# A change to a kernel

A Trainium2 kernel in raw Bass for eight cores. Each change is traced through the code before it is run; then its result is given, and at the end why.

## The inputs

From the reference program:

~~~python
D_MODEL = 1024
BATCH = 8
SEQ = 2048
DEPTH = 1
MEM_TOKENS = 256
MLSTM_WIDTH = D_MODEL
MLSTM_HEADS = 4
MLSTM_HEAD_DIM = MLSTM_WIDTH // MLSTM_HEADS
MLSTM_CONV = 4
MLSTM_QKV_BLOCK = 4
MLSTM_CHUNK = 64
MOBA_WIDTH = D_MODEL // 2
MOBA_HEADS = 4
MOBA_HEAD_DIM = MOBA_WIDTH // MOBA_HEADS
MOBA_BLOCK = 256
MOBA_TOP_K = 3
MOBA_QUERY_GROUP = 32
MEM_WIDTH = D_MODEL // 2
MEM_HEADS = 4
MEM_HEAD_DIM = MEM_WIDTH // MEM_HEADS
MIX_WIDTH = MLSTM_WIDTH + MOBA_WIDTH + MEM_WIDTH
IN_SPLITS = (MLSTM_WIDTH, MLSTM_WIDTH, MOBA_WIDTH, MOBA_WIDTH, MOBA_WIDTH, MOBA_WIDTH, MEM_WIDTH, MEM_WIDTH)
IN_WIDTH = 2 * MLSTM_WIDTH + 4 * MOBA_WIDTH + 2 * MEM_WIDTH
ROPE_THETA = 10000.0
DEEPNORM_ALPHA = (2 * DEPTH) ** 0.25
DEEPNORM_BETA = (8 * DEPTH) ** -0.25
LN_EPS = 1e-5
def setup_inputs(seed: int = 0) -> dict:
    key = jax.random.key(seed)
    ks = jax.random.split(key, 20)
    f32 = jnp.float32
    nrm = lambda k, shp: jax.random.normal(k, shp, dtype=f32)
    x = nrm(ks[0], (BATCH, SEQ, D_MODEL))
    mem = nrm(ks[1], (BATCH, MEM_TOKENS, D_MODEL))
    positions = jnp.broadcast_to(jnp.arange(SEQ, dtype=jnp.int32)[None, :], (BATCH, SEQ))
    w_in = nrm(ks[2], (D_MODEL, IN_WIDTH)) * D_MODEL ** -0.5
    mlstm_conv_w = nrm(ks[3], (MLSTM_CONV, MLSTM_WIDTH)) * MLSTM_CONV ** -0.5
    mlstm_conv_b = 0.01 * nrm(ks[4], (MLSTM_WIDTH,))
    nblk = MLSTM_WIDTH // MLSTM_QKV_BLOCK
    bshape = (nblk, MLSTM_QKV_BLOCK, MLSTM_QKV_BLOCK)
    mlstm_wq = nrm(ks[5], bshape) * MLSTM_QKV_BLOCK ** -0.5
    mlstm_wk = nrm(ks[6], bshape) * MLSTM_QKV_BLOCK ** -0.5
    mlstm_wv = nrm(ks[7], bshape) * MLSTM_QKV_BLOCK ** -0.5
    mlstm_w_gates = nrm(ks[8], (3 * MLSTM_WIDTH, 2 * MLSTM_HEADS)) * (3 * MLSTM_WIDTH) ** -0.5
    b_i = 0.1 * nrm(ks[9], (MLSTM_HEADS,))
    b_f = jnp.linspace(3.0, 6.0, MLSTM_HEADS, dtype=f32) + 0.01 * nrm(ks[10], (MLSTM_HEADS,))
    mlstm_b_gates = jnp.concatenate([b_i, b_f])
    mlstm_norm_g = 1.0 + 0.02 * nrm(ks[11], (MLSTM_WIDTH,))
    mlstm_skip = 1.0 + 0.02 * nrm(ks[12], (MLSTM_WIDTH,))
    w_mem_kv = nrm(ks[13], (D_MODEL, 2 * MEM_WIDTH)) * D_MODEL ** -0.5
    w_out = nrm(ks[14], (MIX_WIDTH, D_MODEL)) * MIX_WIDTH ** -0.5 * DEEPNORM_BETA
    ln_g = 1.0 + 0.02 * nrm(ks[15], (D_MODEL,))
    ln_b = 0.02 * nrm(ks[16], (D_MODEL,))
    return {'x': x, 'mem': mem, 'positions': positions, 'w_in': w_in,
            'mlstm_conv_w': mlstm_conv_w, 'mlstm_conv_b': mlstm_conv_b,
            'mlstm_wq': mlstm_wq, 'mlstm_wk': mlstm_wk, 'mlstm_wv': mlstm_wv,
            'mlstm_w_gates': mlstm_w_gates, 'mlstm_b_gates': mlstm_b_gates,
            'mlstm_norm_g': mlstm_norm_g, 'mlstm_skip': mlstm_skip,
            'w_mem_kv': w_mem_kv, 'w_out': w_out, 'ln_g': ln_g, 'ln_b': ln_b}
~~~

## The kernel

This version passes the check below. Parts that the changes do not touch are left out, as marked.

~~~python
import numpy as np
from contextlib import ExitStack
import concourse.bass as bass
import concourse.mybir as mybir
from concourse.bass_utils import run_bass_kernel_spmd
F32 = mybir.dt.float32
BF16 = mybir.dt.bfloat16
I32 = mybir.dt.int32
AF = mybir.ActivationFunctionType
ALU = mybir.AluOpType
AX = mybir.AxisListType
P = 128
NT = 2048
DM = 1024
# ... lines 15 to 39 left out
class Psum:
    def __init__(self, nc, es, counts):
# ... lines 42 to 46 left out
        self.uses = [[] for _ in range(8)]
    def turn(self, b, key):
        self.uses[b].append(key)
# ... lines 50 to 53 left out
    def is_full(self, key):
        return self.full[self.of[key]], self.nth[key]
    def is_free(self, key):
        return self.free[self.of[key]], self.nth[key]
# ... lines 58 to 61 left out
class Waits:
# ... lines 63 to 65 left out
    def wait_ge(self, sem, value):
        if self.seen.get(sem.name, 0) < value:
            self.eng.wait_ge(sem, value)
            self.seen[sem.name] = value
def weave(main, fill):
    out = []
    tm = sum(c for c, _ in main)
    tf = sum(c for c, _ in fill)
    m = f = 0.0
    k = 0
    for c, it in main:
        out.append(it)
        m += c
        while k < len(fill) and f * tm < m * tf:
            out.append(fill[k][1])
            f += fill[k][0]
            k += 1
    return out + [it for _, it in fill[k:]]
def make_plan():
    MM = 0.2147
    plan = []
    wl = [("xm", 0, 0), ("xm", 1, 0), ("k", 0, 0), ("v", 0, 0)]
    for j in range(4):
# ... lines 89 to 105 stand in the diff
    def unit(i, u):
        return [(4 * 0.06, ("U", i, u))]
    def xm_conv(j):
        ev = [(0, ("halo", j))] if j else []
        for c in range(9):
            if c < 8:
                ev += tile("xm", c, j)
            if c > 0:
                ev.append((4 * MM, ("conv", c - 1, j)))
        return ev
    def kv(j, cs):
        ev = []
        for c in cs:
            ev += tile("k", c, j) + tile("v", c, j)
        return ev + ([(0, ("kmr", j))] if cs[-1] == 3 else [])
    def gates(j):
        ev = [(16 * 0.06, ("gate", j, ci)) for ci in range(4)] + [(0, ("gl", j))]
        ev += tile("k", 0, j) + [(0.2, ("cum", j))]
        u = 0
        for kind, c in (("v", 0), ("k", 1), ("v", 1)):
            for e in tile(kind, c, j):
                ev.append(e)
                if u < 6 and e[0]:
                    ev += unit(4 * j, u)
                    u += 1
        return ev
    plan += [e for _, e in [(0, ("trv", 0, k)) for k in range(4)] + xm_conv(0) + [(0, ("tra", 0)), (0, ("G",))] + gates(0)]
    N = [(i, h) for i in range(16) for h in range(4)]
    for j in range(4):
        main = []
        for n in range(16):
            m = 16 * j + n
            i, h = N[m]
            main.append((0.2, ("S", i, h)))
            if m >= 1:
                main += [(0.4, ("num",) + N[m - 1])] + ([(0, ("cb",) + N[m - 1])] if N[m - 1][0] < 15 else [])
            if m >= 2:
                main.append((0, ("bn",) + N[m - 2]))
            if i < 15:
                main.append((0.25, ("D", i, h)))
# ... lines 146 to 148 left out
            else:
                main.append((0.5, ("skip", j, h)))
            if j:
                if n == 1:
                    main.append((0, ("st1", j - 1)))
                if 2 <= n < 6:
                    main.append((0, ("hn", j - 1, n - 2)))
                if n == 2:
                    main.append((0, ("st2", j - 1)))
                    main[-2], main[-1] = main[-1], main[-2]
                if 3 <= n < 7:
                    main.append((0.5, ("tr", j - 1, n - 3)))
                if n == 7:
                    main.append((0, ("spill", j - 1)))
        fill = kv(j, (2, 3)) + ([] if j < 3 else [(0, ("trl", 0)), (0, ("ldm",))])
        for c in range(8):
            fill += tile("zm", c, j)
            if j < 3 and c % 2 == 1:
                fill.append((0, ("trv", j + 1, c // 2)))
        fill.append((0, ("ldx", j + 2)))
# ... lines 169 to 175 stand in the diff
    for T in range(4):
        for h in range(4):
            items += [("m", T, h, 0, half) for half in range(2)]
        for h in range(4):
            items += [("w", T, h, n, half) for n in range(2 * T + 1) for half in range(2)]
            items += [("n", T, h, 2 * T + 1, 0)]
    heads = {}
    for idx, it in enumerate(items):
        g = 8 * it[1] + it[2] + (0 if it[0] == "m" else 4)
        heads.setdefault(g, []).append(idx)
    def osl(i):
        ev = []
        for half in range(2):
            for s in range(4):
                ev.append((4 * MM, ("O", i, half, s)))
                if half == 0 and s == 1 and i % 4:
                    ev.append((0, ("ln2", i - 1)))
# ... lines 193 to 199 stand in the diff
        if T == 0:
            main += [(0, ("st1", 3)), (0, ("st2", 3)), (0, ("hn", 3, 0))]
            extra = [[(0.5, ("tr", 3, h))] + ([(0, ("hn", 3, h + 1))] if h < 3 else []) for h in range(4)]
            extra[3] += [(0, ("spill", 3)), (0, ("ldln",)), (0, ("ldwo",)), (0, ("kmb",)), (0, ("ldcat", 0))]
        main += [(0.4, ("sc", idx)), (0.4, ("sc", idx + 1))]
        dens = []
        while idx < end:
            if idx + 2 < end:
                main.append((0.4, ("sc", idx + 2)))
            if dens and dens[0][0] <= idx:
                main.append((0.3, ("ot", dens.pop(0)[1])))
            main.append((0.3, ("pv", idx)))
            if extra:
                main += extra.pop(0)
            it = items[idx]
            g = 8 * T + it[2] + (0 if it[0] == "m" else 4)
            if heads[g][-1] == idx:
                main.append((0, ("on", g)))
                dens.append((idx + 2, g))
# ... lines 219 to 226 stand in the diff
        if T in (1, 2):
            sel = [(0.8, ("sg", T + 1))] + [(0, ("smax", T + 1, k)) for k in range(4)] + [(0, ("spen", T + 1))]
            sel += [(0.3, ("sT", T + 1, h)) for h in range(4)]
        if T > 0:
            o = []
# ... lines 232 to 234 left out
            if sel:
                step = len(o) // (len(sel) + 1)
                o2 = []
                for k in range(len(o)):
                    o2.append(o[k])
                    if k % step == step - 1 and k // step < len(sel):
# ... lines 241 to 254 stand in the diff
        return nc.dram_tensor(name, list(shape), dt, kind="ExternalInput").ap()
    xT_d = din("xT", [DM, NT])
    x_d = din("x", [NT, DM])
    memT_d = din("memT", [DM, 256])
    pos_d = din("pos", [1, NT], I32)
    w_in_d = din("w_in", [DM, INW])
    w_kv_d = din("w_kv", [DM, 1024])
    w_out_d = din("w_out", [2048, DM])
# ... lines 263 to 272 left out
    lng_d = din("ln_g", [1, DM])
    lnb_d = din("ln_b", [1, DM])
    invf_d = din("invf", [P, 1])
    y_d = nc.dram_tensor("y", [NT, DM], F32, kind="ExternalOutput").ap()
    catm_d = nc.dram_tensor("catm_s", [4, P, 8, 512], BF16, kind="Internal").ap()
    trig_d = nc.dram_tensor("trig_s", [4, P, 1024], F32, kind="Internal").ap()
    w_in_v = w_in_d.rearrange("(kc p) n -> p kc n", p=P)
    w_kv_v = w_kv_d.rearrange("(kc p) n -> p kc n", p=P)
# ... lines 281 to 287 stand in the diff
        arena = es.enter_context(nc.sbuf_tensor("arena", [P, ARENA_BYTES // 2], BF16))
        ps = [es.enter_context(nc.psum_tensor("ps%d" % k, [P, 512], F32)) for k in range(8)]
        def view(off, shape, dt=BF16):
            esz = 2 if dt == BF16 else 4
            n = 1
            for s_ in shape[1:]:
                n *= s_
            nbytes = n * esz
            assert off % 4 == 0 and off + nbytes <= ARENA_BYTES, (off, nbytes)
            ap = arena[0:shape[0], off // 2: (off + nbytes) // 2]
            if dt != BF16:
                ap = ap.bitcast(dt)
            if len(shape) == 3:
                ap = ap.rearrange("p (a b) -> p a b", a=shape[1])
            elif len(shape) == 4:
                ap = ap.rearrange("p (a b c) -> p a b c", a=shape[1], b=shape[2])
            return ap
# ... lines 305 to 323 left out
        KA = view(0, [P, 4, NT])
        VA = view(16384, [P, 16, 4 * 130]).rearrange("p k (h d) -> p k h d", h=4)
        WR = [view(33024 + 8192 * s_, [P, 8, 512]) for s_ in range(3)]
# ... lines 327 to 333 left out
        XM = [view(84224 + 8240 * s_, [P, 8, 515]) for s_ in range(2)]
        XC = [view(100704 + 8192 * s_, [P, 8, 512]) for s_ in range(2)]
        CATM = [view(117088 + 8192 * s_, [P, 8, 512]) for s_ in range(2)]
# ... lines 337 to 341 left out
        QT = [view(160176 + 2048 * s_, [P, 8, P]) for s_ in range(2)]
        KH = [view(168368 + 2048 * s_, [P, 8, P]) for s_ in range(2)]
        VU = [view(172464 + 2064 * s_, [P, 4, 258]) for s_ in range(2)]
# ... lines 345 to 347 left out
        WQK, _, WVB = [view(189488 + 2048 * s_, [P, 8, P]) for s_ in range(3)]
# ... lines 349 to 353 left out
        GI = view(o + 1024, [P, 4, 8], F32)
        LF = view(o + 1152, [P, 16], F32)
        ST6 = view(o + 1216, [P, 16, 6], F32)
        MV = [view(o + 1600 + 128 * s_, [P, 16, 2], F32) for s_ in range(2)]
        V2, RSTD, NMR = [view(o + 1856 + 64 * s_, [P, 16], F32) for s_ in range(3)]
        MEMT = view(84224, [P, 8, 256])
# ... lines 360 to 369 stand in the diff
        ST4 = view(159408, [P, 2, 12], F32)
        MV4 = view(159504, [P, 2, 2], F32)
        SC4 = view(159520, [P, 2, 4], F32)
# ... lines 373 to 379 stand in the diff
        SELT = [view(84224, [8, 4, 512]), view(154032, [8, 4, 512])]
        def sig(name, step=1):
            return Sig(nc, es, counts, name, step)
        bank = Psum(nc, es, counts)
        d_small = sig("d_small", 16)
        d_w = [sig("d_w%d" % k, 16) for k in range(3)]
# ... lines 386 to 399 left out
        st, stat_v, stat_a = sig("st"), sig("stat_v"), sig("stat_a")
        hn, tgd, outm = sig("hn"), sig("tgd"), sig("outm")
        km, top, gscore = sig("km"), sig("top"), sig("gscore")
        pv, rdn = sig("pv"), sig("rdn")
        lnv, lna = sig("lnv"), sig("lna")
        sl128 = [slice(i * P, (i + 1) * P) for i in range(16)]
# ... lines 406 to 413 stand in the diff
        def by_act(kind, c):
            return c % 4 != 3 if kind == "xm" else kind in ("qc", "v", "vm") or (kind == "km" and c % 2 == 1)
        def item_head(idx):
            kind, T, h = ITEMS[idx][0:3]
            return 8 * T + h + (0 if kind == "m" else 4)
        def own_parts(idx):
            kind, T, h, n, half = ITEMS[idx]
            if kind == "m":
                return [(half, 0, (0, 1, 2, 3), False)]
            if kind == "n":
                return [(2 * n, 0, (2, 3), True), (2 * n + 1, 256, (3,), True)]
            if n == 2 * T:
                return [(2 * n, 0, (0, 1, 2, 3), True)] if half == 0 else [(2 * n + 1, 128, (1, 2, 3), True)]
            return [(2 * n + half, 0, (0, 1, 2, 3), False)]
# ... lines 428 to 430 left out
        def at_quarter(g, quarter):
            ks = [(idx, kc) for idx in HEADS[g] for kc, _, qs, _ in own_parts(idx) if quarter in qs]
# ... lines 433 to 437 left out
        def uses(ev):
            kind, a = ev[0], ev[1:]
# ... lines 440 to 443 left out
            if kind == "O":
                return [ev[0:3]] if a[2] == 0 else [], [ev[0:3]] if a[2] == 3 else []
            if kind == "G":
                three = [ev, ("M", 0), ("M", 1)]
                return three, three
            if kind == "D":
                both = [ev + (0,), ev + (1,)]
# ... lines 451 to 453 left out
            if kind == "pv":
                g = item_head(a[0])
                own = [("o", g, 0), ("o", g, 1)]
                return own if a[0] == HEADS[g][0] else [], own if a[0] == HEADS[g][-1] else []
            if kind in ("ot", "conv", "cum", "U", "S", "num", "tr", "sg", "sT"):
                return [ev], [ev]
            return [], []
        BANK, ended, going = {}, [-8 + b for b in range(8)], set()
        for n, ev in enumerate(PLAN):
            begins, ends = uses(ev)
# ... lines 464 to 466 left out
            for u in ends:
                going.remove(BANK[u])
                ended[BANK[u]] = n + 0.1 * ends.index(u)
        LAST_M = {T: max(k for k, it in enumerate(ITEMS) if it[0] == "m" and it[1] == T) for T in range(4)}
        LAST_I = {T: max(k for k, it in enumerate(ITEMS) if it[1] == T) for T in range(4)}
        with nc.Block() as block:
            @block.tensor
            def _(pe):
# ... lines 475 to 479 left out
                def project(kind, c, j, s):
# ... lines 481 to 483 left out
                    if s == 0:
                        if g == 0:
                            w.wait_ge(*d_w0[c]["w"])
                        else:
                            w.wait_ge(*d_w[sl][g])
                        if kind in ("km", "vm"):
# ... lines 490 to 495 left out
                    for kc in (2 * s, 2 * s + 1):
                        if kind in ("v", "za", "zc"):
                            mm = pe.matmul(ps[b][:], X[j % 2][:, kc, sl128[c]], WR[sl][:, kc, :], start=kc == 0, stop=kc == 7)
                        elif kind == "km":
                            mm = pe.matmul(ps[b][:, 0:256], WR[sl][:, kc, cs], MEMT[:, kc, :], start=kc == 0, stop=kc == 7)
                        elif kind == "vm":
                            mm = pe.matmul(ps[b][:], MEMT[:, kc, cs], WR[sl][:, kc, :], start=kc == 0, stop=kc == 7)
                        else:
                            mm = pe.matmul(ps[b][:], WR[sl][:, kc, cs], X[xslot(kind, j)[1]][:, kc, :], start=kc == 0, stop=kc == 7)
# ... lines 505 to 524 left out
                def gate(j, ci):
# ... lines 526 to 531 left out
                    for c in range(8):
                        pe.matmul(ps[b][:, 8 * ci:8 * ci + 8], XC[j % 2][:, c, sl128[ci]], GB[:, c, 0:8], start=c == 0, stop=False)
# ... lines 534 to 536 left out
                def cumulate(j):
                    w.wait_ge(*consts["last"])
# ... lines 539 to 543 left out
                def key_weights():
                    w.wait_ge(*d_bdT["wg"])
                    for half in range(2):
                        b = BANK["M", half]
                        acquire(b, ("M", half))
                        for k in range(4):
                            mm = pe.matmul(ps[b][:, sl128[k]], WT32[0][:, 4 * half + k, :], WT32[1][:, 4 * half + k, :], start=True, stop=True)
                        mm.then_inc(*bank.filled(("M", half)))
                def unit(i, u):
# ... lines 553 to 556 left out
                    b = BANK["U", i, u]
                    acquire(b, ("U", i, u))
                    for k in range(4):
                        c = 4 * (u % 2) + k
                        if u < 2:
                            mm = pe.matmul(ps[b][:, sl128[k]], WQK[:, c, :], XC[j % 2][:, c, sl128[ci]], start=True, stop=True)
                        elif u < 4:
                            mm = pe.matmul(ps[b][:, sl128[k]], XM[j % 2][:, c, 3 + ci * P:3 + (ci + 1) * P], WVB[:, c, :], start=True, stop=True)
                        else:
                            mm = pe.matmul(ps[b][:, sl128[k]], XC[j % 2][:, c, sl128[ci]], ident[:], start=True, stop=True)
                    mm.then_inc(*bank.filled(("U", i, u)))
                def m_scores(i, h):
                    w.wait_ge(*bank.is_free(("U", i, h // 2)))
                    b = BANK["S", i, h]
                    acquire(b, ("S", i, h))
                    for dc in range(2):
                        mm = pe.matmul(ps[b][:, 0:P], XC[i // 4 % 2][:, 2 * h + dc, sl128[i % 4]], QT[i % 2][:, 2 * h + dc, :], start=dc == 0, stop=dc == 1)
                    mm.then_inc(*bank.filled(("S", i, h)))
                def m_delta(i, h):
                    w.wait_ge(*bank.is_free(("U", i, 2 + h // 2)))
                    w.wait_ge(*bank.is_free(("U", i, 4 + h // 2)))
# ... lines 578 to 582 left out
                def m_num(i, h):
                    w.wait_ge(*bank.is_free(("U", i, 2 + h // 2)))
# ... lines 585 to 594 left out
                def transposes(j, h):
                    w.wait_ge(*consts["last"])
# ... lines 597 to 604 left out
                def scores(idx):
                    kind, T, h, n, half = ITEMS[idx]
                    b = BANK["s", idx]
                    qa = QA[T % 2]
                    acquire(b, ("s", idx))
# ... lines 610 to 616 stand in the diff
                        w.wait_ge(*rot["k", h, kc // 4])
                        w.wait_ge(*consts["last"])
                        selw = n < 2 * T and T >= 2
                        own = n == 2 * T
                        if T >= 2:
                            w.wait_ge(*bank.is_free(("sT", T, h)))
                        lo = own_parts(idx)[0][1]
                        mm = pe.matmul(ps[b][:, lo:512], KA[:, h, sl128[kc]], qa[:, h, lo:512], start=True, stop=not (selw or own))
# ... lines 625 to 630 left out
                    else:
                        w.wait_ge(*rot["k", h, n // 2])
                        w.wait_ge(*rot["q", h, T])
                        for hf in range(2):
                            lo, hi = 256 * hf, 256 + P * hf
                            pe.matmul(ps[b][:, lo:hi], KA[:, h, sl128[2 * n + hf]], qa[:, h, 256 + P * hf:512], start=True, stop=False)
                            mm = pe.matmul(ps[b][:, lo:lo + P], ident[:], triA[:], start=False, stop=True)
                    mm.then_inc(*bank.filled(("s", idx)))
                def values(idx):
                    kind, T, h, n, half = ITEMS[idx]
                    g = item_head(idx)
                    if idx == HEADS[g][0]:
# ... lines 643 to 646 left out
                    for kc, lo, quarters, _ in own_parts(idx):
                        if kind == "m":
                            w.wait_ge(*bank.is_free(("vm", half, 0)))
                            w.wait_ge(*pads["vm"])
# ... lines 651 to 654 left out
                        for k, quarter in enumerate(quarters):
                            b = BANK["o", g, quarter // 2]
                            o = quarter % 2 * 130
                            first, last = at_quarter(g, quarter)
                            mm = pe.matmul(ps[b][:, o:o + 129], E[:, idx % 4, lo + k * P:lo + (k + 1) * P], v, start=quarter % 2 == 0 and (idx, kc) == first, stop=quarter % 2 == 1 and (idx, kc) == last)
                            if quarter % 2 == 1 and (idx, kc) == last:
                                mm.then_inc(*bank.filled(("o", g, quarter // 2)))
                            elif kc == own_parts(idx)[-1][0] and quarter == 3:
                                mm.then_inc(*pv.inc(idx))
                def turn_out(g):
                    w.wait_ge(*consts["last"])
# ... lines 666 to 668 left out
                    for quarter in range(4):
                        mm = pe.transpose(ps[b][:].bitcast(BF16)[:, sl128[quarter]], ON[:, g % 2, sl128[quarter]], ident[:])
                    mm.then_inc(*bank.filled(("ot", g)))
                def sel_gate(T):
                    b = BANK["sg", T]
                    acquire(b, ("sg", T))
                    w.wait_ge(*km["mean"])
                    for h in range(4):
                        w.wait_ge(*rot["q", h, T])
                        for q4 in range(4):
                            mm = pe.matmul(ps[b][:, (4 * h + q4) * 8:(4 * h + q4 + 1) * 8], QA[T % 2][:, h, sl128[q4]], kmb[:, h, :], start=True, stop=True)
                    mm.then_inc(*bank.filled(("sg", T)))
                def sel_turn(T, h):
# ... lines 682 to 684 left out
                    for q4 in range(4):
                        mm = pe.transpose(ps[b][:].bitcast(BF16)[0:8, sl128[q4]], SELB[:, 4 * h + q4, :], ident[:])
                    mm.then_inc(*bank.filled(("sT", T, h)))
                def output(i, half, s):
                    T = i // 4
                    b = BANK["O", i, half]
                    if s == 0:
                        acquire(b, ("O", i, half))
# ... lines 693 to 695 left out
                    for kc in range(4 * s, 4 * s + 4):
                        src = CATA[T][:, kc, sl128[i % 4]] if kc < 8 else CATHI[T % 2][:, kc - 8, sl128[i % 4]]
                        mm = pe.matmul(ps[b][:], src, WO[:, kc, half * 512:(half + 1) * 512], start=kc == 0, stop=kc == 15)
                    if s == 3:
                        mm.then_inc(*bank.filled(("O", i, half)))
                for ev in PLAN:
                    kind, a = ev[0], ev[1:]
# ... lines 703 to 713 left out
                    elif kind == "U":
# ... lines 715 to 736 left out
            def _(act):
                w = Waits(act)
                def evacuate(kind, c, j):
                    key = (kind, c, j)
                    src = ps[BANK[key]]
                    if kind in ("zm", "za", "zc"):
                        w.wait_ge(*bank.is_full(key))
                        if kind == "zm":
                            dst = CATM[j % 2][:, c, :]
# ... lines 746 to 758 stand in the diff
                        if kind == "xm":
                            dst, src_ = XM[j % 2][:, c, 3:515], src[:]
                            if j >= 2:
                                w.wait_ge(*bank.is_full(("U", 4 * (j - 2) + 3, 3)))
# ... lines 763 to 773 stand in the diff
                            dst, src_ = VM[:, c, :, 0:128], src[:].rearrange("p (h d) -> p h d", h=4)
                        act.copy(dst, src_).then_inc(*bank.freed(key))
                def conv(c, j):
                    w.wait_ge(*bank.is_full(("conv", c, j)))
                    w.wait_ge(*d_small["skip"])
                    if j >= 2:
                        w.wait_ge(*bank.is_free(("tr", j - 2, 3)))
                        w.wait_ge(*bank.is_full(("U", 4 * (j - 2) + 3, 5)))
# ... lines 782 to 787 left out
                def gate_logs(j):
                    w.wait_ge(*bank.is_free(("gate", j)))
                    w.wait_ge(*consts["last"])
# ... lines 791 to 796 left out
                def gate_exps(j):
                    w.wait_ge(*bank.is_free(("cum", j)))
                    if j >= 2:
                        w.wait_ge(*stat_v["v2", j - 2])
                        w.wait_ge(*bank.is_free(("D", 4 * (j - 2) + 3, 3, 1)))
                        w.wait_ge(*bank.is_free(("U", 4 * (j - 2) + 3, 5)))
                    act.activation(out=WX[j % 2], in_=GT, func=AF.Exp).then_inc(*wx.inc(j))
                def unit(i, u):
                    if u < 4:
                        w.wait_ge(*bank.is_full(("U", i, u)))
                        if i >= 2:
                            w.wait_ge(*bank.is_full(("num", i - 2, 3)))
                        if u < 2:
                            dst = QT[i % 2][:, 4 * u:4 * u + 4, :]
                        else:
                            dst = VU[i % 2][:, 2 * (u - 2):2 * (u - 2) + 2, 0:256]
                        src = ps[BANK["U", i, u]][:].rearrange("p (a b) -> p a b", a=dst.shape[1])
                        act.copy(dst, src).then_inc(*bank.freed(("U", i, u)))
                def skip(j, h):
                    w.wait_ge(*bank.is_full(("U", 4 * j + 3, 5)))
# ... lines 817 to 843 left out
                def scores(idx):
                    w.wait_ge(*bank.is_full(("s", idx)))
                    if idx >= 4:
                        gp = item_head(idx - 4)
                        w.wait_ge(*(pv[idx - 4] if idx - 4 != HEADS[gp][-1] else bank.is_full(("o", gp, 1))))
# ... lines 849 to 856 left out
                def sel_turn(T, h):
                    w.wait_ge(*bank.is_full(("sT", T, h)))
                    if T == 2:
                        w.wait_ge(*bank.is_full(("vm", 1, 0)))
                    act.copy(SELT[T % 2][0:8, h, :], ps[BANK["sT", T, h]][:].bitcast(BF16)[0:8, 0:512]).then_inc(*bank.freed(("sT", T, h)))
                def row_root(i):
                    k = i % 2
                    w.wait_ge(*lnv["ag", i])
                    w.wait_ge(*consts["last"])
# ... lines 866 to 868 left out
                for ev in PLAN:
                    kind, a = ev[0], ev[1:]
# ... lines 871 to 880 left out
                    elif kind == "U":
# ... lines 882 to 899 left out
            def _(dve):
                w = Waits(dve)
                rots = []
                def angles(j, part):
                    if part == 0:
# ... lines 905 to 910 left out
                        dve.tensor_scalar(POS, POS, invf[:, 0:1], None, ALU.mult).then_inc(*trig_v.inc("b", j))
# ... lines 912 to 928 left out
                def evacuate(kind, c, j):
                    key = (kind, c, j)
                    src = ps[BANK[key]]
                    if kind in ("q", "k"):
# ... lines 933 to 938 left out
                        rots.append(key)
                        w.wait_ge(*bank.is_full(key))
                        dve.tensor_tensor(RT1, src[:], COS, ALU.mult)
                        dve.tensor_tensor(RT2[0:64, :], src[64:128, :], SIN[0:64, :], ALU.mult)
                        dve.tensor_tensor(RT2[64:128, :], src[0:64, :], SIN[64:128, :], ALU.mult).then_inc(*bank.freed(key))
                    elif kind in ("xm", "km") and not by_act(kind, c):
                        w.wait_ge(*bank.is_full(key))
                        if kind == "xm":
                            if j >= 2:
                                w.wait_ge(*bank.is_full(("U", 4 * (j - 2) + 3, 3)))
                            dve.tensor_copy(XM[j % 2][:, c, 3:515], src[:]).then_inc(*bank.freed(key))
                        else:
                            dve.tensor_copy(KMT[:, c, :], src[:, 0:256]).then_inc(*bank.freed(key))
# ... lines 952 to 957 left out
                def gate_weights():
                    w.wait_ge(*bank.is_full(("G",)))
                    dve.tensor_copy(GB.rearrange("p a b -> p (a b)"), ps[BANK["G",]][:, 0:128]).then_inc(*bank.freed(("G",)))
                    for half in range(2):
                        w.wait_ge(*bank.is_full(("M", half)))
                        dve.tensor_copy(WQK[:, 4 * half:4 * half + 4, :].rearrange("p a b -> p (a b)"), ps[BANK["M", half]][:]).then_inc(*bank.freed(("M", half)))
# ... lines 964 to 971 left out
                def gate_sums(j):
# ... lines 973 to 980 left out
                    dve.tensor_scalar(GT[:, 48:64], tot, -1.0, None, ALU.mult).then_inc(*gvec.inc("n", j))
                    w.wait_ge(*gvec["w", j])
                    dve.tensor_tensor(GT[:, 16:32], GT[:, 0:16], tot, ALU.subtract).then_inc(*bank.freed(("cum", j)))
                def unit(i, u):
                    if u >= 4:
                        j, ci = divmod(i, 4)
                        w.wait_ge(*bank.is_full(("U", i, u)))
# ... lines 988 to 992 left out
                        dve.tensor_tensor(KH[i % 2][:, 2 * h0:2 * h0 + 4, :].rearrange("p (h c) d -> p h (c d)", h=2),
                                          ps[BANK["U", i, u]][:].rearrange("p (h d) -> p h d", h=2),
                                          kh.unsqueeze(2).to_broadcast([P, 2, 256]), ALU.mult).then_inc(*bank.freed(("U", i, u)))
                def m_mask(i, h):
# ... lines 997 to 999 left out
                    w.wait_ge(*consts["last"])
# ... lines 1001 to 1003 left out
                    dve.scalar_tensor_tensor(SM[:, h % 2, :], ps[BANK["S", i, h]][:, 0:P], WX[i // 4 % 2][:, n:n + 1], triT[:], ALU.mult, ALU.mult).then_inc(*bank.freed(("S", i, h)))
                def m_state(i, h):
                    n = 4 * (i % 4) + h
                    for dc in range(2):
# ... lines 1008 to 1012 left out
                        dve.scalar_tensor_tensor(C32[:, h, dc, 0:257], C32[:, h, dc, 0:257], WX[i // 4 % 2][:, 48 + n:49 + n], ps[BANK["D", i, h, dc]][:, 0:257], ALU.mult, ALU.add).then_inc(*bank.freed(("D", i, h, dc)))
# ... lines 1014 to 1019 left out
                def stat_square(j):
# ... lines 1021 to 1025 left out
                    if parts[0][1] < 16:
                        parts.append((parts[0][1], 16, 0))
                    for k, (lo, hi, s1) in enumerate(parts):
                        dn = TOT[:, s1:s1 + hi - lo, 256]
                        dve.scalar_tensor_tensor(V2[:, lo:hi], dn, -1.0, dn, ALU.mult, ALU.max).then_inc(*stat_v.inc("abs", j, k))
# ... lines 1031 to 1033 left out
                    dve.tensor_tensor(V2, V2, V2, ALU.mult).then_inc(*stat_v.inc("sq", j))
                    w.wait_ge(*stat_v["sq", j])
                    w.wait_ge(*st["ag", 4 * j + 3, 3])
                    dve.scalar_tensor_tensor(V2, V2, LN_EPS, MV[j % 2][:, :, 1], ALU.mult, ALU.add).then_inc(*stat_v.inc("v2", j))
                def stat_mean(j):
# ... lines 1039 to 1041 left out
                    dve.scalar_tensor_tensor(NMR, MV[j % 2][:, :, 0], -1.0, RSTD, ALU.mult, ALU.mult).then_inc(*stat_v.inc("nmr", j))
                def transposes(j, h):
# ... lines 1044 to 1046 left out
                    for ec in range(2):
# ... lines 1048 to 1050 left out
                        stt = dve.scalar_tensor_tensor(
                            TG[:, ec, :].rearrange("p (ci t) -> p ci t", ci=4), pT[:, :, ec, :], normg[:, c:c + 1],
                            XC[j % 2][:, c, :].rearrange("p (ci t) -> p ci t", ci=4), ALU.mult, ALU.add)
                        stt.then_inc(*(tgd.inc(j, h) if ec == 0 else bank.freed(("tr", j, h))))
                def block_sums(j):
                    for h in range(4):
                        w.wait_ge(*rot["k", h, j])
                        dve.tensor_reduce(km32[:, h, 2 * j:2 * j + 2], KA[:, h, 512 * j:512 * j + 512].rearrange("p (n k) -> p n k", n=2), AX.X, ALU.add).then_inc(*km.inc("sum", h, j))
                def block_means():
                    w.wait_ge(*km["sum", 3, 3])
                    dve.tensor_scalar(kmb[:], km32[:], 1.0 / 256.0, None, ALU.mult).then_inc(*km.inc("mean"))
                def normalise(g):
                    T, hh = divmod(g, 8)
                    z, h = (1, hh) if hh < 4 else (0, hh - 4)
                    kz = "zc" if z else "za"
                    views = []
                    for b in range(2):
                        o = ps[BANK["o", g, b]][:, 0:260].rearrange("p (q d) -> p q d", q=2)
                        w.wait_ge(*bank.is_full(("o", g, b)))
                        dve.reciprocal(RD[:, g % 2, 2 * b:2 * b + 2], o[:, :, 128]).then_inc(*rdn.inc(g, b))
                        views.append(o)
                    if g >= 2:
                        w.wait_ge(*bank.is_full(("ot", g - 2)))
                    for quarter in range(4):
# ... lines 1075 to 1081 stand in the diff
                def sel_gate(T):
                    w.wait_ge(*bank.is_full(("sg", T)))
                    w.wait_ge(*consts["last"])
                    if T == 3:
                        w.wait_ge(*bank.is_full(("sT", 2, 3)))
                    gsb = GSB.rearrange("p (h q) b -> p h (q b)", h=4)
# ... lines 1088 to 1092 left out
                def sel_penalty(T):
# ... lines 1094 to 1096 left out
                    dve.tensor_scalar(SELB, GSB, -1.0, 30000.0, ALU.add, ALU.mult).then_inc(*gscore.inc("pen", T))
                def output(i, half):
                    k = i % 2
                    xr = XROW[row_slot(i)][:, half * 512:(half + 1) * 512]
                    w.wait_ge(*d_xr[row_slot(i)][i])
                    w.wait_ge(*bank.is_full(("O", i, half)))
                    dve.scalar_tensor_tensor(xr, xr, ALPHA, ps[BANK["O", i, half]][:], ALU.mult, ALU.add).then_inc(*bank.freed(("O", i, half)))
                    w.wait_ge(*bank.is_free(("O", i, half)))
                    dve.bn_stats(ST4[:, k, 6 * half:6 * half + 6], xr).then_inc(*lnv.inc("bn", i, half))
# ... lines 1106 to 1111 left out
                def row_scale(i):
# ... lines 1113 to 1116 left out
                    dve.scalar_tensor_tensor(xr, xr, MV4[:, k, 0:1], LNG, ALU.subtract, ALU.mult).then_inc(*lnv.inc("g", i))
                    w.wait_ge(*lnv["g", i])
                    dve.scalar_tensor_tensor(xr, xr, SC4[:, k, 1:2], LNB, ALU.mult, ALU.add).then_inc(*lnv.inc("y", i))
                w.wait_ge(*d_small["skip"])
                w.wait_ge(*consts["ident"])
                for c in range(8):
                    for tap in range(4):
                        ts = dve.tensor_scalar(DIAG[:, c, tap, :], ident[:], convw[:, c, tap:tap + 1], None, ALU.mult)
                    ts.then_inc(*dw.inc(c))
                for ev in PLAN:
                    kind, a = ev[0], ev[1:]
# ... lines 1128 to 1139 left out
                    elif kind == "U":
# ... lines 1141 to 1172 left out
            def _(pool):
                w = Waits(pool)
                def load(s, label, dst, src):
                    pool.dma_start(out=dst, in_=src).then_inc(*s.inc(*label))
                def band(t, pattern, base, op=ALU.is_ge):
                    pool.affine_select(out=t, in_=t, pattern=pattern, compare_op=op, fill=0.0, base=base, channel_multiplier=-1).then_inc(*consts.inc(consts.n))
# ... lines 1179 to 1191 stand in the diff
                    load(d_x[n % 2], (n,), X[n % 2][:], xT_v[:, :, 512 * (n % 4):512 * (n % 4) + 512])
                def load_pos(j):
                    if j:
                        w.wait_ge(*trig_v["c", j - 1])
                    load(d_pos, (j,), POS, pos_d[:, 512 * j:512 * j + 512].partition_broadcast(P))
                def rotate(kind, c, j):
                    key = (kind, c, j)
                    w.wait_ge(*bank.is_free(key))
                    if kind == "k":
                        dst = KA[:, c, 512 * j:512 * j + 512]
                    else:
                        dst = QA[j % 2][:, c, :]
                        if j == 0:
                            w.wait_ge(*bank.is_free(("tr", 2, 3)))
                        elif j == 1:
                            w.wait_ge(*bank.is_full(("U", 15, 3)))
                        else:
                            w.wait_ge(*bank.is_full(("s", LAST_I[j - 2])))
                    pool.tensor_tensor(dst, RT1, RT2, ALU.add).then_inc(*rot.inc(*key))
# ... lines 1211 to 1215 left out
                def gated_out(j, h):
                    for ec in range(2):
# ... lines 1218 to 1220 left out
                        pool.tensor_tensor(CATM[j % 2][:, c, :], TG[:, ec, :], CATM[j % 2][:, c, :], ALU.mult).then_inc(*outm.inc(j, h, ec))
                load(d_x[0], ("lo",), X[0][:, 0:4, :], xT_v[:, 0:4, 0:512])
                load(d_w0[0], ("w",), WR[0][:, :, 0:P], w_in_v[:, :, 0:P])
                load(d_x[0], (0,), X[0][:, 4:8, :], xT_v[:, 4:8, 0:512])
                for c in range(1, 4):
                    load(d_w0[c], ("w",), WR[0][:, :, c * P:(c + 1) * P], w_in_v[:, :, c * P:(c + 1) * P])
                pool.memset(ident[:], 1.0).then_inc(*consts.inc("one", "ident"))
                w.wait_ge(*consts["one", "ident"])
                pool.affine_select(out=ident[:], in_=ident[:], pattern=[[1, P]], compare_op=ALU.is_equal, fill=0.0, base=0, channel_multiplier=-1).then_inc(*consts.inc("ident"))
# ... lines 1230 to 1232 left out
                load(d_bd, ("v",), WVB[:], wv_d)
# ... lines 1234 to 1245 left out
                pool.tensor_scalar(triA[:], triA[:], -1.0, 30000.0, ALU.add, ALU.mult).then_inc(*consts.inc("tri"))
                for j in range(4, 8):
                    pool.memset(negm[:].rearrange("p h (j r c) -> p h j r c", j=4, r=2)[:, :, j - 4, :, j:8], -1e30).then_inc(*(consts.inc("last") if j == 7 else consts.inc("neg", j)))
# ... lines 1249 to 1252 left out
                for ev in PLAN:
                    kind, a = ev[0], ev[1:]
                    if kind == "ldw":
                        load_weights(*a)
                    elif kind == "ldx":
# ... lines 1258 to 1266 left out
                    elif kind == "ldm":
                        w.wait_ge(*bank.is_full(("U", 11, 3)))
                        w.wait_ge(*halo[3])
                        load(d_mem, ("mem",), MEMT[:], memT_v)
                        pool.memset(VM[:, :, :, 128:130], 1.0).then_inc(*pads.inc("vm"))
                    elif kind == "ldwo":
# ... lines 1273 to 1275 left out
                        for q4 in range(4):
                            load(d_wo, (q4,), WO[:, 4 * q4:4 * q4 + 4, :], w_out_v[:, 4 * q4:4 * q4 + 4, :])
            @block.sync
            def _(sp):
                w = Waits(sp)
                def load_row(i):
                    sp.dma_start(out=XROW[row_slot(i)], in_=x_d[sl128[i], :]).then_inc(*d_xr[row_slot(i)].inc(i))
# ... lines 1283 to 1301 left out
                def store_row(i):
                    s_ = row_slot(i)
                    w.wait_ge(*lnv["y", i])
                    sp.dma_start(out=y_d[sl128[i], :], in_=XROW[s_]).then_inc(*d_y[s_].inc(i))
# ... lines 1306 to 1309 left out
                for n, (dst, src) in enumerate(small):
                    sp.dma_start(out=dst[:], in_=src).then_inc(*(d_small.inc("skip") if n == 5 else d_small.inc(n)))
                w.wait_ge(*d_w[1][1])
                for n, (dst, src) in enumerate([(WT32[0], wqT_d), (WT32[1], wkT_d), (WT32[2], wvT_d), (WG32, wg_d)]):
                    sp.dma_start(out=dst[:], in_=src).then_inc(*(d_bdT.inc("wg") if n == 3 else d_bdT.inc(n)))
                for ev in PLAN:
                    kind, a = ev[0], ev[1:]
                    if kind == "tra":
                        spill_trig(*a)
                    elif kind == "trl":
# ... lines 1320 to 1324 left out
                    elif kind == "ldln":
                        w.wait_ge(*hn[3, 3, 3])
                        w.wait_ge(*bank.is_full(("U", 15, 3)))
                        sp.dma_start(out=LNG, in_=lng_d.partition_broadcast(P)).then_inc(*d_ln.inc("g"))
                        sp.dma_start(out=LNB, in_=lnb_d.partition_broadcast(P)).then_inc(*d_ln.inc("b"))
# ... lines 1330 to 1344 left out
def _prep_shared(inp):
# ... lines 1346 to 1374 left out
    sh["ln_g"] = np.ascontiguousarray(np.asarray(inp["ln_g"], dtype=f).reshape(1, DM))
    sh["ln_b"] = np.ascontiguousarray(np.asarray(inp["ln_b"], dtype=f).reshape(1, DM))
    half = 64
# ... lines 1378 to 1400 left out
~~~

## The check

Each version is built for the chip and then run in the instruction-level simulator with its race detector on. The run must end, and the outputs must be finite and agree with the reference within bounds. A version can fail by a data race, a semaphore race, a deadlock, NaN or inf, wrong values, a read of memory that it has not written, or a refusal by the build. The simulator fills memory that was never written with NaN and refuses most reads of bytes that still belong to an earlier tile. The race detector takes semaphore waits and drains, with what follows from them, as order. Queue order serves between TensorE's matmuls and transposes, except in the row-tile case below; on another engine it does not order a compute instruction's write after an earlier compute instruction's read, whatever the distance. It also counts as data races, when nothing orders them, two engines on one PSUM bank and 32-partition quadrant, reads included; two matmuls from different row tiles of one tiling mode into one bank and quadrant; and two Pool instructions in which different Q7 cores both read or both write the same 16 partitions, the cores being counted from each operand's start partition. A wait on an engine's compute instruction covers its earlier compute instructions. Most reads of SBUF or PSUM bytes last written under another tensor's name are refused, padding included.

## Change 1, to the kernel above

~~~diff
--- before.py
+++ after.py
@@ -89,17 +89,19 @@
         wl += [("zm", 0, j), ("zm", 1, j)]
         if j < 3:
             wl += [("xm", 0, j + 1), ("xm", 1, j + 1), ("k", 0, j + 1), ("v", 0, j + 1)]
-    wl += [("km", 0, 0), ("vm", 0, 0), ("q", 0, 0), ("qc", 0, 0)]
-    for T in range(4):
-        wl += [("za", 0, T), ("zc", 0, T)] + ([("q", 0, T + 1), ("qc", 0, T + 1)] if T < 3 else [])
+    wl += [("q", 0, 0), ("km", 0, 0), ("vm", 0, 0), ("qc", 0, 0)]
+    wl += [("za", 0, 0), ("zc", 0, 0), ("q", 0, 1), ("qc", 0, 1), ("za", 0, 1), ("zc", 0, 1)]
+    slot = [g % 3 for g in range(len(wl) - 7)] + [1, 2, 0, 2, 0, 1, 2]
     last = {"xm": 8, "zm": 8, "vm": 2}
+    twice = ("q", "qc", "za", "zc")
     def tile(kind, c, j):
         n = 2 * MM * (0.5 if kind == "km" else 1.0)
         ev = [(n, ("pj", kind, c, j, s)) for s in range(4)]
-        if c % 4 == min(4, last.get(kind, 4)) - 1:
-            g = wl.index((kind, c // 4, j))
-            if g + 3 < len(wl):
-                ev.append((0, ("ldw", g + 3)))
+        if c % 4 == min(4, last.get(kind, 4)) - 1 and (kind not in twice or j % 2):
+            g = wl.index((kind, c // 4, j // 2 if kind in twice else j))
+            later = [k for k in range(g + 1, len(wl)) if slot[k] == slot[g]]
+            if later and wl[later[0]] != ("za", 0, 1):
+                ev.append((0, ("ldw", later[0])))
         return ev
     def tiles(kind, j):
         return [e for c in range(last.get(kind, 4)) for e in tile(kind, c, j)]
@@ -169,7 +171,7 @@
         if j < 3:
             fill += xm_conv(j + 1) + [(0, ("tra", j + 1))] + gates(j + 1)
         else:
-            fill += tiles("km", 0) + tiles("vm", 0) + tiles("q", 0) + tiles("qc", 0)
+            fill += tiles("q", 0) + [(0, ("trl", 1))] + tiles("km", 0) + tiles("vm", 0) + tiles("qc", 0) + tiles("q", 1) + tiles("qc", 1)
         plan += weave(main, fill)
     plan += [("num", 15, 3), ("bn", 15, 2), ("bn", 15, 3)]
     items = []
@@ -193,7 +195,10 @@
         return ev + [(0, ("ln1", i))]
     idx = 0
     for T in range(4):
-        plan += [e for _, e in tiles("za", T) + tiles("zc", T)] + [("ldx", 4 + T + 2)] * (T < 2)
+        if T == 0:
+            plan += [e for _, e in tiles("za", 0) + tiles("zc", 0)] + [("ldx", 6)]
+        elif T == 2:
+            plan += [("ldw", wl.index(("za", 0, 1)))] + [e for _, e in tiles("q", 3) + tiles("qc", 3) + tiles("za", 2) + tiles("zc", 2)]
         end = idx + sum(1 for it in items if it[1] == T)
         main = []
         extra = []
@@ -219,8 +224,12 @@
             idx += 1
         main += [(0.3, ("ot", g)) for _, g in dens]
         fill = []
-        if T < 3:
-            fill += [(0, ("trl", T + 1))] + tiles("q", T + 1)
+        if T == 0:
+            fill += tiles("za", 1) + tiles("zc", 1) + [(0, ("ldx", 7))]
+        elif T == 1:
+            fill += [(0, ("trl", 2))] + tiles("q", 2) + [(0, ("trl", 3))]
+        elif T == 2:
+            fill += tiles("za", 3) + tiles("zc", 3)
         else:
             fill.append((0, ("ldcat", 3)))
         sel = []
@@ -241,14 +250,14 @@
                         o2.append(sel[k // step])
                 o = o2
             fill += o
-        if T < 3:
-            fill += tiles("qc", T + 1)
+        if T == 1:
+            fill += tiles("qc", 2)
         plan += weave(main, fill)
     plan.append(("ldr",))
     for i in range(12, 16):
         plan += [e for _, e in osl(i)]
     plan.append(("ln2", 15))
-    return plan, wl, items, heads
+    return plan, wl, slot, items, heads
 def build_nc(counts):
     nc = bass.Bass("TRN2", target_bir_lowering=False)
     def din(name, shape, dt=F32):
@@ -281,7 +290,7 @@
     w_out_v = w_out_d.rearrange("(kc p) n -> p kc n", p=P)
     xT_v = xT_d.rearrange("(kc p) t -> p kc t", p=P)
     memT_v = memT_d.rearrange("(kc p) t -> p kc t", p=P)
-    PLAN, WL, ITEMS, HEADS = make_plan()
+    PLAN, WL, SLOT, ITEMS, HEADS = make_plan()
     W_COL = {"xm": 0, "zm": 1024, "q": 2048, "k": 2560, "v": 3072, "za": 3584, "qc": 4096, "zc": 4608}
     with ExitStack() as es:
         ARENA_BYTES = 206 * 1024 - 4544
@@ -360,10 +369,10 @@
         KMT = view(88320, [P, 4, 256])
         VM = view(90368, [P, 2, 4 * 130]).rearrange("p k (h d) -> p k h d", h=4)
         QA = [view(100704, [P, 4, 512]), view(92464, [P, 4, 512])]
-        QC = view(104800, [P, 4, 512])
+        QC = [view(104800, [P, 4, 512]), view(96560, [P, 4, 512])]
         WO = view(108896, [P, 16, 1024])
         XROW = [view(141664, [P, DM], F32), view(145760, [P, DM], F32), view(0, [P, DM], F32), view(4096, [P, DM], F32)]
-        LNG, LNB = view(96560, [P, DM], F32), view(149856, [P, DM], F32)
+        LNG, LNB = view(191104, [P, DM], F32), view(149856, [P, DM], F32)
         GSB = view(158128, [P, 16, 8], F32)
         TOP8 = view(158640, [P, 16, 8], F32)
         SELB = view(159152, [P, 16, 8])
@@ -373,7 +382,7 @@
         CATHI = view(160176, [P, 2, 8 * 512])
         CATHI = [CATHI[:, s_, :].rearrange("p (c t) -> p c t", c=8) for s_ in range(2)]
         E = view(176560, [P, 4, 512])
-        Z = view(180656, [P, 2, 4 * 512]).rearrange("p g (c d) -> p g c d", c=4)
+        Z = [view(o_, [P, 2, 4 * 512]).rearrange("p g (c d) -> p g c d", c=4) for o_ in (180656, 33024 + 8192, 180656, 57600)]
         ON = view(188976, [P, 2, 512])
         RD = view(191024, [P, 2, 4], F32)
         CATA = [view(197168, [P, 8, 512])] * 3 + [view(73984, [P, 8, 512])]
@@ -406,8 +415,8 @@
         TWO_PI = 2.0 * np.pi
         LN_S = float(np.log(SC256))
         def wslot(kind, c, j):
-            g = WL.index((kind, c // 4, j))
-            return g, g % 3
+            g = WL.index((kind, c // 4, j // 2 if kind in ("q", "qc", "za", "zc") else j))
+            return g, SLOT[g]
         def xslot(kind, j):
             n = j if kind in ("xm", "zm", "k", "v") else 4 + j
             return n, n % 2
@@ -610,7 +619,7 @@
                     if kind == "m":
                         w.wait_ge(*bank.is_free(("km", h, 0)))
                         w.wait_ge(*bank.is_free(("qc", h, T)))
-                        mm = pe.matmul(ps[b][:], KMT[:, h, half * P:(half + 1) * P], QC[:, h, :], start=True, stop=True)
+                        mm = pe.matmul(ps[b][:], KMT[:, h, half * P:(half + 1) * P], QC[T % 2][:, h, :], start=True, stop=True)
                     elif kind == "w":
                         kc = 2 * n + half
                         w.wait_ge(*rot["q", h, T])
@@ -746,13 +755,17 @@
                             if j >= 2:
                                 w.wait_ge(*d_cats[j - 2])
                         else:
-                            dst = Z[:, int(kind == "zc"), c, :]
+                            dst = Z[j][:, int(kind == "zc"), c, :]
                             if j == 0:
                                 w.wait_ge(*bank.is_full(("num", 15, 3)))
                                 w.wait_ge(*bank.is_free(("D", 14, 3, 1)))
                                 w.wait_ge(*cbf[14, 3])
+                            elif j == 1:
+                                w.wait_ge(*bank.is_full(("qc", 3, 1)))
+                            elif j == 2:
+                                w.wait_ge(*bank.is_free(("o", 7, 1)))
                             else:
-                                w.wait_ge(*bank.is_free(("o", 8 * j - 1, 1)))
+                                w.wait_ge(*bank.is_full(("zc", 3, 2)))
                         act.activation(out=dst, in_=src[:], func=AF.Silu).then_inc(*bank.freed(key))
                     elif by_act(kind, c):
                         w.wait_ge(*bank.is_full(key))
@@ -763,11 +776,13 @@
                         elif kind == "v":
                             dst, src_ = VA[:, 4 * j + c, :, 0:128], src[:].rearrange("p (h d) -> p h d", h=4)
                         elif kind == "qc":
-                            dst, src_ = QC[:, c, :], src[:]
+                            dst, src_ = QC[j % 2][:, c, :], src[:]
                             if j == 0:
                                 w.wait_ge(*bank.is_free(("tr", 2, 3)))
+                            elif j == 1:
+                                w.wait_ge(*bank.is_full(("U", 15, 3)))
                             else:
-                                w.wait_ge(*bank.is_full(("s", LAST_M[j - 1])))
+                                w.wait_ge(*bank.is_full(("s", LAST_M[j - 2])))
                         elif kind == "km":
                             dst, src_ = KMT[:, c, :], src[:, 0:256]
                         else:
@@ -1075,7 +1090,7 @@
                         b = quarter // 2
                         w.wait_ge(*rdn[g, b])
                         w.wait_ge(*bank.is_free((kz, quarter, T)))
-                        stt = dve.scalar_tensor_tensor(ON[:, g % 2, sl128[quarter]], views[b][:, quarter % 2, 0:128], RD[:, g % 2, quarter:quarter + 1], Z[:, z, quarter, sl128[h]], ALU.mult, ALU.mult)
+                        stt = dve.scalar_tensor_tensor(ON[:, g % 2, sl128[quarter]], views[b][:, quarter % 2, 0:128], RD[:, g % 2, quarter:quarter + 1], Z[T][:, z, quarter, sl128[h]], ALU.mult, ALU.mult)
                         if quarter == 1:
                             stt.then_inc(*bank.freed(("o", g, 0)))
                     stt.then_inc(*bank.freed(("o", g, 1)))
@@ -1179,13 +1194,15 @@
                 def load_weights(g):
                     kind, part, j = WL[g]
                     if g >= 3:
-                        k0, p0, j0 = WL[g - 3]
-                        w.wait_ge(*bank.is_full((k0, 1 if k0 == "vm" else 4 * p0 + 3, j0)))
+                        k0, p0, j0 = WL[max(k for k in range(g) if SLOT[k] == SLOT[g])]
+                        w.wait_ge(*bank.is_full((k0, 1 if k0 == "vm" else 4 * p0 + 3, 2 * j0 + 1 if k0 in ("q", "qc", "za", "zc") else j0)))
+                    if (kind, j) == ("za", 1):
+                        w.wait_ge(*bank.is_free(("o", 15, 1)))
                     if kind in ("km", "vm"):
                         src = w_kv_v[:, :, 0:512] if kind == "km" else w_kv_v[:, :, 512:1024]
                     else:
                         src = w_in_v[:, :, W_COL[kind] + 512 * part:W_COL[kind] + 512 * part + 512]
-                    load(d_w[g % 3], (g,), WR[g % 3][:], src)
+                    load(d_w[SLOT[g]], (g,), WR[SLOT[g]][:], src)
                 def load_x(n):
                     if n >= 2:
                         w.wait_ge(*bank.is_full(("zm", 7, n - 2) if n < 6 else ("zc", 3, n - 6)))
~~~

### Trace

**Step 1. Hunks in order.**
- `make_plan`: the weight list becomes 34 entries, with a `slot` list. `q`, `qc`, `za` and `zc` share one load for two values of j. `ldw` events follow slots.
- j = 3 fill: `q` 0 goes ahead of `km` and `vm`; `trl 1`, `q` 1 and `qc` 1 are added.
- T preludes and fills: `za`/`zc`, `q`, `qc`, `ldx 7` and `trl` move.
- Views: `QC` becomes two buffers, `LNG` moves to 191104, `Z` becomes four views.
- `wslot`, the score matmul, ACT evacuation waits, `normalise` and `load_weights` follow.

**Step 2. Weight slots.** Indices: zm(3) 22 and 23, q0 24, km 25, vm 26, qc0 27, za0 28, zc0 29, q1 30, qc1 31, za1 32, zc1 33. `slot` is g % 3 for 0 to 26, then 1,2,0,2,0,1,2.
- Chains: slot 0 is 21, 24, 29, 31; slot 1 is 22, 25, 27, 32; slot 2 is 23, 26, 28, 30, 33.
- Is each later entry loaded once, after its predecessor's last use? `q` j=1 issues 29, km issues 27, vm issues 28, `za` j=1 issues 30, `zc` j=1 issues 31, `q` j=3 issues 33. Entry 32 is excluded after `qc` j=1 and issued at T = 2.
- `load_weights(29)` waits for full ("q", 3, 1); 27 waits for ("km", 3, 0); 28 for ("vm", 1, 0). `2 * j0 + 1` names the second user each time. The slot chains hold.

**Step 3. X slots.** X[0] holds n = 4 for q0, qc0, za0, zc0; `ldx 6` waits for ("zc", 3, 0). X[1] holds n = 5; `ldx 7` waits for ("zc", 3, 1), which on TensorE follows q1, qc1 and za1. Both overwrites are covered.

**Step 4. Moved buffers.**
- `QC[1]` covers 96560 to 100656, inside XM[1] (92464 to 100704). The j = 1 write waits for full ("U", 15, 3), the last TensorE read of XM[1]. `qc` 2 and 3 wait for `LAST_M[j - 2]`.
- `LNG` covers 191104 to 195200, beyond `RD`, which ends at 191088, and over WQK/WVB. `ldln` waits for full ("U", 15, 3).
- `Z[1]` at 41216 is WR[1]: its write waits for full ("qc", 3, 1), and reload 32 waits for free ("o", 15, 1), the last read by `normalise` in T = 1.
- `Z[2]` reuses `Z[0]` after free ("o", 7, 1).
- `Z[3]` begins at 57600, where WR[2] ends. The view there is in left-out lines; full ("zc", 3, 2) suits X[0].

**Step 5. Waits met by the moved `q` 0 tiles.** On the Pool queue `rotate("q", c, 0)` has `w.wait_ge(*bank.is_free(("tr", 2, 3)))`, because QA[0] at 100704 lies on XC[0]. That count comes from DVE's `transposes(2, 3)` through `bank.freed(("tr", j, h))`. Does the plan still place `tr` 2,3 ahead of `q` 0?

**Step 6. Weave at j = 3, fill side.** A full tile costs 8 × 0.2147 = 1.7176. In tile units:
- `kv(3, (2, 3))` is 4 and `zm` 8, so `q` 0 begins at 12.
- After it come q0 4, km 2, vm 2, qc0 4, q1 4 and qc1 4, a total of 32.
- The last part of tile `q` c = 0 is emitted once the main fraction passes 12.75/32 = 39.8 percent. For c = 1 the mark is 13.75/32 = 43.0 percent.

Before the change the total was 24 and `q` began at 16, or 66.7 percent.

**Step 7. Weave at j = 3, main side.** Each n costs S 0.2 and num 0.4, plus D 0.25 when i < 15. `tr` 2,h costs 0.5 at n = 3, 4, 5, 6. `skip` costs 0.5, and its (j, h) key fits n = 12 to 15. Lines 146 to 148 are left out; six 0.24 units per chunk for i + 1 = 13, 14, 15 fit there.
- With those units spread evenly, n = 0 to 3 cost 5.34, n = 4 brings 7.05, and n = 5 brings 8.76.
- At n = 6, S, num, D and units bring 9.97 before `tr` 2,3. The total is 20.92, so `tr` 2,3 follows the 47.7 percent point.
- Without any units there, the total is 16.6 and the point is 7.45/16.6 = 44.9 percent.

Both exceed 43.0. Heavier units would push the point later, since 7 of the 12 steps that carry them come before it. So `q` c = 0 and c = 1 both finish in PLAN before ("tr", 2, 3). With even units, c = 1 finishes right after num at n = 6 (9.36/20.92 = 44.7 percent).

**Step 8. Following the engines.** DVE walks `for ev in PLAN`.
- At `q` c = 0 it writes RT1 and RT2 and frees the bank.
- Pool reaches `rotate("q", 0, 0)` and stops on free ("tr", 2, 3).
- At `q` c = 1 DVE must write RT1 again: `dve.tensor_tensor(RT1, src[:], COS, ALU.mult)`. There is one RT1/RT2 pair, Pool reads it in `pool.tensor_tensor(dst, RT1, RT2, ALU.add)`, and `rots.append(key)` keeps the previous key. The wait itself is among the left-out lines 933 to 938. An overwrite of RT1 without a wait on the previous rotation would be a race for consecutive `k` tiles such as c = 0 and c = 1 of j = 0 in the version that passes, so that wait exists.
- DVE therefore waits for `rot["q", 0, 0]`, Pool waits for `transposes(2, 3)`, and that instruction stands later in DVE's own stream. The Trainium skill's ScalarE/VectorE/GpSimdE queues are strict FIFO, so DVE cannot pass its wait. The cycle closes.

**Step 9. Could something break the cycle?** Freed banks do not help, since neither wait is for a bank of `q`. A further edge: `gated_out(2, 3)` runs on Pool after ("tr", 2, 3) and reads TG, so the next TG reuse would stall behind the blocked rotation as well. The exact dispatch lines are left out; a rotation moved past tr 2,3 would still leave DVE stuck at c = 1 before that event.

**Step 10. The other waits at the end of j = 3.** `rotate("q", 0, 1)` and `qc` 1 wait for full ("U", 15, 3). `q` 1 starts at 24/32 = 75 percent, near the last units of i = 15; `qc` 1 at 87.5 percent is later. TensorE owes nothing to those rotations, so no second cycle is visible.

**Step 11. Weighing.** Slots, X, Z, QC and LNG have their waits. The moved `q` 0 meets a wait on an event that DVE reaches only afterwards, on every schedule, because order is fixed by PLAN. The remaining doubt is in the left-out unit costs and the RT1 wait. The forecast is a hang of DVE and Pool in the j = 3 pass, before any output row is stored.

Verdict before the run: it deadlocks (chance of passing: 7 in 100).

### Result

The version deadlocked.

~~~text
DeadlockException: Deadlock detected!
simulate(): machine quiescent with 5 timeline(s) still parked — deadlock:
  Core 0: ACT waits for PE, PE waits for ACT.
  Core 0: ACT is stuck at I-6190 (EventSemaphore, just before kernel.py:843): full2 (Sem102) is 58 and must be >= 59. PE I-2711 (Matmult, kernel.py:602) would add 1, but comes 9 instructions after I-2702, where PE is stuck; 53 more instructions would add to it.
  Core 0: PE is stuck at I-2702 (EventSemaphore, just before kernel.py:509): free4 (Sem112) is 56 and must be >= 57. ACT I-6215 (TensorCopy, kernel.py:829) would add 1, but comes 25 instructions after I-6190, where ACT is stuck; 55 more instructions would add to it.
  Core 0: DVE is stuck at I-8115 (EventSemaphore, just before kernel.py:956): rot (Sem150) is 16 and must be >= 17. PL I-9391 (TensorTensor, kernel.py:1227) would add 1, but comes 1 instruction after I-9390, where PL is stuck; 15 more instructions would add to it.
  Core 0: PL is stuck at I-9390 (EventSemaphore, just before kernel.py:1227): free3 (Sem111) is 57 and must be >= 58. ACT I-6205 (TensorCopy, kernel.py:790) would add 1, but comes 15 instructions after I-6190, where ACT is stuck; 49 more instructions would add to it.
  Core 0: SP is stuck at I-9522 (EventSemaphore, just before kernel.py:1306): free5 (Sem113) is 56 and must be >= 57. ACT I-6213 (TensorCopy, kernel.py:829) would add 1, but comes 23 instructions after I-6190, where ACT is stuck; 48 more instructions would add to it.
~~~

## Trying a fix

Steps 5 to 8 found it. DVE I-8115 needs rot 17, the rotation of q 0; PL I-9390 likely holds at free ("tr", 2, 3), DVE's later work, not the ACT copy named. PE and ACT wait downstream. A repair must put ("tr", 2, 3) before q 0 in PLAN.

~~~diff
--- before.py
+++ after.py
@@ -172,5 +172,5 @@
             fill += xm_conv(j + 1) + [(0, ("tra", j + 1))] + gates(j + 1)
         else:
-            fill += tiles("q", 0) + [(0, ("trl", 1))] + tiles("km", 0) + tiles("vm", 0) + tiles("qc", 0) + tiles("q", 1) + tiles("qc", 1)
+            fill += tiles("km", 0) + tiles("vm", 0) + tiles("q", 0) + [(0, ("trl", 1))] + tiles("qc", 0) + tiles("q", 1) + tiles("qc", 1)
         plan += weave(main, fill)
     plan += [("num", 15, 3), ("bn", 15, 2), ("bn", 15, 3)]
~~~

The first q tile now ends past 16.75/32 = 52.3 percent, while ("tr", 2, 3) stands near 47.7 percent, likely below 50 even with units bunched early. Each weight slot keeps its order of users. The risks are the unit costs in left-out lines, the shorter gap around trl 1, and faults in Z[3] or LNG that the deadlock hid. The margin is modest but the order on DVE should hold. Chance of passing: 72 in 100.

The patched version passed the check.

The pass bears out the cure: with `q` 0 behind `km` and `vm`, the rotation's wait is met and no later fault shows; on a chip the patched version was not run. The "must" of the try is too strong: the cycle closes only at the second `q` 0 tile, where DVE waits for the first rotation, and a repair could also change the buffers behind the two waits. No wait is added. Given up is the early place of `q` 0, and `trl` 1 now has 4 tile units before `q` 1, not 8. The place of ("tr", 2, 3) rests partly on left-out unit lines.

## Why change 1 failed

Each engine takes its work in PLAN order, and the Trainium skill's strict FIFO for the VectorE and GpSimd queues lets nothing pass a wait. A wait on Pool for a DVE event is therefore safe only if DVE reaches that event before it waits for Pool work that stands behind that wait. Before the change `q` 0 began at 66.7 percent of the fill, behind ("tr", 2, 3). By those rules a chip would hang too (not run).

The trace in hindsight. The forecast was right, with the real cause. Steps 5 to 8 decided it, and their marks for the two `q` tiles and for ("tr", 2, 3) recount. The run settles the left-out RT1 wait that step 8 inferred: DVE I-8115 stands just before the write of RT1 and needs rotation 17. It also fixes the wait of Pool: of the two printed before the first `q` rotation, the one for that tile's own bank is met, since DVE had gone on to the next tile, so I-9390 waits for ("tr", 2, 3).

Step 4 is false in "`RD`, which ends at 191088": 191024 plus 2 × 4 × 4 bytes is 191056; `LNG` at 191104 still clears it. The placing of the units in step 7 and the TG edge in step 9 rest on left-out lines; no run shows that edge. Step 10 is too strong in "TensorE owes nothing to those rotations": DVE waits for a rotation before it frees the next `q` tile's bank, and a later use of that bank on TensorE waits for it. That no second cycle arises there is borne out by the patched version, which keeps `q` 1 and `qc` 1 in this fill at the same marks.

To carry over. When work is moved earlier in a shared plan, compare its new position with every event its consumers wait for; here a Pool wait on a DVE event that stands behind DVE's own wait for Pool closes a cycle.
